# A change to a kernel

A Trainium2 kernel in Tile. Each change is traced through the code before it is run; then its result is given, and at the end why.

## The inputs

From the reference program:

~~~python
D_MODEL = 1024
BATCH = 1
SEQ = 1024
DEPTH = 1
MEM_LEN = 256
D_MIX = D_MODEL
GM_WIDTH = D_MIX // 2
CHUNK = 128
GM_HEAD_DIM = 128
GM_HEADS = GM_WIDTH // GM_HEAD_DIM
SSM_WIDTH = D_MIX // 4
SSM_GROUP = 16
SSM_GROUPS = SSM_WIDTH // SSM_GROUP
SSM_STATE = 64
XA_WIDTH = D_MIX - GM_WIDTH - SSM_WIDTH
XA_HEADS = 4
XA_HEAD_DIM = XA_WIDTH // XA_HEADS
IN_WIDTH = 3 * GM_WIDTH + 2 * SSM_WIDTH + 2 * XA_WIDTH
SPLITS = (GM_WIDTH, 2 * GM_WIDTH, 3 * GM_WIDTH,
          3 * GM_WIDTH + SSM_WIDTH, 3 * GM_WIDTH + 2 * SSM_WIDTH,
          3 * GM_WIDTH + 2 * SSM_WIDTH + XA_WIDTH)
DN_ALPHA = (2 * DEPTH) ** 0.25
DN_BETA = (8 * DEPTH) ** -0.25
LN_EPS = 1e-5
DT_MIN = 0.001
DT_MAX = 0.1
_first_inputs = first_inputs
_narrow_inputs = first_inputs
HEAD_DIM = 64
HG_HEADS = 4
HG_KEY = 64
HG_VAL = 64
SB_HEADS = 6
FOX_HEADS = 6
HG_KW = HG_HEADS * HG_KEY
HG_WIDTH = HG_HEADS * HG_VAL
SB_WIDTH = SB_HEADS * HEAD_DIM
FOX_WIDTH = FOX_HEADS * HEAD_DIM
HG_CHUNK = 64
def setup_inputs(seed=0):
    out = dict(first_inputs(seed))
    for name, value in second_inputs(seed + 1).items():
        if name != "x":
            out[name + "_2"] = value
    for name, value in third_inputs(seed + 2).items():
        if name != "x":
            out[name + "_3"] = value
    return out
def setup_inputs(seed=0):
    import zlib
    import numpy as np
    out = dict(_drawn_inputs(seed))
    spreads = {}
    factors = {}
    for name, (base, spread) in spreads.items():
        noise = np.random.default_rng([zlib.crc32(name.encode()), seed]).standard_normal(out[name].shape)
        drawn = base * np.exp(spread * noise) if base else spread * noise
        out[name] = __import__('jax').numpy.asarray(drawn.astype(out[name].dtype))
    for name, factor in factors.items():
        out[name] = (out[name] * factor).astype(out[name].dtype)
    return out
~~~

## The kernel

This version passes the check below. Parts that the changes do not touch are left out, as marked.

~~~python
import itertools
import math
from contextlib import ExitStack, contextmanager
import numpy as np
import concourse.bass as bass
import concourse.tile as tile
from concourse import act_sets, mybir
F32 = mybir.dt.float32
F32R = mybir.dt.float32r
BF16 = mybir.dt.bfloat16
AF = mybir.ActivationFunctionType
ALU = mybir.AluOpType
# ... lines 13 to 15 left out
P = 128
T = 1024
D = 1024
KT = 8
HF = 512
# ... lines 21 to 25 left out
LINEAR = ("G", "G", "G", "G", "g")
# ... lines 27 to 138 left out
class Norm:
    def __init__(self, row, extra):
        self.xs = [[None, None] for _ in range(KT)]
        self.ms, self.cols = [None, None], [None, None]
        self.rst = OnUse(lambda hf: row(self.cols[hf]))
        self.e2 = OnUse(lambda hf: extra(self.ms[hf]))
class Kern:
    def __init__(self, ctx, tc, d):
        self.tc, self.nc, self.d = tc, tc.nc, d
        nc = self.nc
        self.sb = ctx.enter_context(tc.tile_pool(name="sb", bufs=1, reuse_waits="tile"))
        self.dr = ctx.enter_context(tc.tile_pool(name="dr", bufs=1, space=DRAM))
        self.ctx = ctx
        self.pools = {}
        self.wb = ctx.enter_context(tc.tile_pool(name="wb", bufs=3, reuse_waits="tile"))
        self.pb = ctx.enter_context(tc.tile_pool(name="pb", bufs=1, space=PSUM, reuse_waits="tile"))
        self.wturn = self.turn = 0
        self.bufs = {"X": 16, "S": 32}
        self.pools["S"] = ctx.enter_context(tc.tile_pool(name="sp", bufs=1, reuse_waits="tile"))
        cn = self.sb.tile([P, len(CONSTS), P], F32, tag="cn", name="cn")
# ... lines 159 to 161 left out
        vc = self.sb.tile([P, d["vecs"].shape[1]], F32, tag="vc", name="vc")
        self.cn, self.vc = cn, vc
        self.epsc = {}
        self.idb, self.cau, self.strict = (self.sb.tile([P, P], BF16, name=n) for n in ("idb", "cau", "strict"))
        for m, op in ((self.cau, ALU.is_ge), (self.strict, ALU.is_gt)):
            nc.gpsimd.memset(m, 0.0)
            nc.gpsimd.affine_select(m, m, [[-1, P]], op, NEG, base=0, channel_multiplier=1)
        self.nhalf = self.sb.tile([P, 8], F32, name="nhalf")
        nc.gpsimd.memset(self.nhalf, -0.5)
        self.onesw = self.ones[:, 0:1].to_broadcast([P, HF])
# ... lines 172 to 178 stand in the diff
        nc.sync.dma_start(self.vc, d["vecs"])
        nc.vector.tensor_copy(self.idb, self.ident)
    def v(self, name, i=0):
        o = VECS[name][0] + i
        return self.vc[:, o:o + 1]
    def vs(self, name):
        o, n = VECS[name]
        return self.vc[:, o:o + n]
    def cst(self, val):
        if val not in self.epsc:
            t = self.sb.tile([P, 1], F32, tag=f"cst{len(self.epsc)}", name="cst")
            self.nc.gpsimd.memset(t, val)
            self.epsc[val] = t
        return self.epsc[val]
    def h(self, name, tag="G", dt=F32, shape=(P, HF)):
        return self.pools.get(tag, self.sb).tile(list(shape), dt, tag=tag, bufs=self.bufs[tag], name=name)
    def small(self, name, shape, dt=F32, bufs=2):
        return self.sb.tile(list(shape), dt, tag=f"s_{name}", bufs=bufs, name=name)
    @contextmanager
    def phase(self, name, nw=0, accs=LINEAR, side="left", **banks):
        with ExitStack() as cx:
            self.nw = nw
            if nw:
                self.wx = cx.enter_context(self.tc.tile_pool(name="w" + name, bufs=nw, side=side, reuse_waits="tile"))
            self.px = cx.enter_context(self.tc.tile_pool(name="p" + name, bufs=1, space=PSUM, reuse_waits="tile"))
            self.banks = banks
            self.accs = accs
            yield
# ... lines 207 to 209 left out
    def acc(self):
        self.turn += 1
        return self.pt(self.accs[self.turn % len(self.accs)])
    def load_ln_exp(self, after=None):
        with ExitStack() as cx:
            if after is not None:
                cx.enter_context(self.tc.issue_after(after.ins))
            self.table = self.nc.scalar.add_instruction(mybir.InstLoadActFuncSet(name=self.nc.get_next_instruction_name(), act_func_set_id=LN_EXP_SET))
    def ln(self, out, x, **kw):
        if self.table is None:
# ... lines 220 to 222 left out
    def load_w(self, src, n=1024):
# ... lines 224 to 226 left out
        raw = self.wb.tile([P, KT * P], F32, tag="WR", bufs=2, name="wr")
        hi = pool.tile([P, KT * P], F32R, tag="WH", name="wh")
        lo = pool.tile([P, KT * P], F32R, tag="WL", name="wl")
        dst = raw[:, :n]
        if len(src.shape) == 3:
            dst = dst.rearrange("p (n c) -> p n c", n=src.shape[1])
        nc.sync.dma_start(dst, src)
        nc.scalar.copy(hi[:, :n], raw[:, :n])
# ... lines 235 to 241 left out
    def product(self, w, xs, hf, evict, nk=KT, off=0):
        hi, lo = w
        ps = self.acc()
# ... lines 245 to 249 left out
    def split_w(self, src):
# ... lines 251 to 253 left out
        hi = pool.tile([P, KT * P], F32R, tag="WH", name="wh")[:, :n]
        lo = pool.tile([P, KT * P], F32R, tag="WL", name="wl")[:, :n]
        self.nc.scalar.copy(hi, src)
        self.nc.vector.tensor_tensor(lo, src, hi.bitcast(F32), op=ALU.subtract)
        return hi, lo
    def blocks_of_input(self, pe, x, xf, nm, ha, hb, scale, soon=()):
        nc = self.nc
        V, A = nc.vector, nc.scalar
        B = {n: [None] * 4 for n in ("11", "12", "21", "22", "T1", "T2", "T3", "T4")}
        new = lambda dt=F32: pe.tile([P, HF], dt, tag="E", bufs=24, name="xe")
        def parts(n, k, hf):
            src = x[k][hf]
            hi, lo = (self.h("xs" + c, "S", F32R) for c in "hl") if n in ("11", "21", "22", "T1") else (new(F32R), new(F32R))
            A.copy(hi, src)
            V.tensor_tensor(lo, src, hi.bitcast(F32), op=ALU.subtract)
            B[n][k % 4] = (hi, lo)
        for hf, names in ((ha, ("11", "21")), (hb, ("12", "22"))):
            self.spill(x, xf, hf)
            _, nm.cols[hf] = self.inverse_rms(self.squares(new, [x[k][hf] for k in UPPER]), D, tag="n", bank="o")
            if hf == hb:
                yield B
            for k in UPPER:
                scale(k, hf)
                parts(names[k // 4], k, hf)
            yield B
# ... lines 279 to 284 left out
        yield B
# ... lines 286 to 301 left out
        r1, r2 = (self.wb.tile([P, KT * P], F32, tag="WR", bufs=2, name="wr") for _ in range(2))
        nc.sync.dma_start(r1, src1)
        nc.sync.dma_start(r2, src2)
        lo, hi = slice(0, HF), slice(HF, 2 * HF)
# ... lines 306 to 315 left out
        hi, lo = w
# ... lines 317 to 319 left out
    def block_gemm(self, pool, w, B, out, early=False):
        A = self.nc.scalar
# ... lines 322 to 348 left out
    def plain_gemm(self, w, B, ha, hf, evict, between=None):
        ps = self.pt("G")
# ... lines 351 to 356 left out
    def gemm_steps(self, src, xs, evict, nk=KT, halves=(0, 1)):
        w = self.load_w(src, nk * P)
        for hf in halves:
# ... lines 360 to 384 left out
    def split(self, x, name, scale=None, tag="S", eng="act", shape=(P, HF)):
        nc = self.nc
        hi = self.h(name + "h", tag, F32R, shape)
        lo = self.h(name + "l", tag, F32R, shape)
# ... lines 389 to 407 left out
        ps = self.pt(bank)
# ... lines 409 to 418 left out
    def rows(self, u, heads=1, bank="t", blocks=4):
        tp = self.pt(bank)
# ... lines 421 to 429 left out
        ps = self.pt(tag)
        self.nc.tensor.matmul(ps, self.ones if lhs is None else lhs, x, start=True, stop=True)
        return ps
    def block1(self):
        nc, d, tc = self.nc, self.d, self.tc
        xs = [[None, None] for _ in range(KT)]
# ... lines 436 to 438 left out
        with tc.tile_pool(name="b1", bufs=1, reuse_waits="tile") as p1:
            with self.phase("ba", accs=("G", "G", "g", "o"), G=2, m=2):
                w0 = self.load_w(d["w_in"][12])
                with tc.tile_pool(name="b1r", bufs=1, reuse_waits="tile") as pr:
# ... lines 443 to 458 left out
                with tc.tile_pool(name="ssm", bufs=1, reuse_waits="tile") as pm:
# ... lines 460 to 470 left out
            with self.phase("bb", 1, accs=("g", "o"), s=1, G=2), tc.tile_pool(name="ck", bufs=1, reuse_waits="tile") as pk:
                with tc.tile_pool(name="b1g", bufs=1, reuse_waits="tile") as pgl:
# ... lines 473 to 485 left out
                    kst, vst = self.cross_prep(pk)
# ... lines 487 to 497 left out
                with tc.tile_pool(name="ca", bufs=1, reuse_waits="tile") as pc, tc.tile_pool(name="b1v", bufs=1, reuse_waits="tile") as pv:
# ... lines 499 to 502 left out
                yt = [[None, None] for _ in range(KT)]
# ... lines 504 to 507 left out
    def open_x(self):
        self.xpool = self.tc.tile_pool(name="xp", bufs=1, side="right", reuse_waits="tile")
# ... lines 510 to 534 left out
        pb = self.pt("G")
        nc.tensor.matmul(pb, self.ones[0:1, :], bs, start=True, stop=True)
        bf = bh.rearrange("p h t -> p (h t)")
        nc.vector.scalar_tensor_tensor(bf, pb, 0.5, bf, op0=ALU.mult, op1=ALU.add)
# ... lines 539 to 541 left out
        for hf in range(2):
# ... lines 543 to 575 left out
    def ssm(self, pm, xbd, ybd):
# ... lines 577 to 613 left out
        pl = ts(yv, 1.0 / 8, ALU.mult, 1.0, ALU.add)
# ... lines 615 to 625 left out
        ts(nr, 12582912.0, ALU.subtract, out=nr)
# ... lines 627 to 632 left out
        nc.scalar.activation(s2, r, AF.Sin, scale=0.5)
        nc.scalar.activation(c2t, ab, AF.Sin, scale=-0.5, bias=self.cst(math.pi / 2))
# ... lines 635 to 650 left out
        ts(fim, sg, ALU.mult, out=fim)
# ... lines 652 to 684 left out
        pw = [(cs, sn)]
        for _ in range(9):
            c0, s0 = pw[-1]
# ... lines 688 to 708 left out
        for gb in range(4):
# ... lines 710 to 734 left out
            tp = pm.tile([P, 4, P], F32, tag="tp", name="tp")
# ... lines 736 to 742 left out
            for q in range(2):
                pq = self.pt("t")
# ... lines 745 to 771 left out
            for g in range(4):
                o = py[:, g * P:(g + 1) * P]
                nc.tensor.matmul(o, tp[:, g, :], xg[:, g, :], start=True, stop=False)
                nc.tensor.matmul(o, wb[:, g].rearrange("p t c -> p (t c)"), hs[:, g, :], start=False, stop=True)
            yo = pm.tile([P, 4, P], F32, tag="yo", name="yo")
            nc.scalar.copy(yo.rearrange("p g k -> p (g k)"), py)
            for t in range(8):
                nc.sync.dma_start(ybd[64 * gb:64 * gb + 64, t, :].rearrange("(g c) k -> c g k", c=16), yo[t * 16:(t + 1) * 16])
    def av_out(self, po, odd, out, dens=None):
# ... lines 781 to 783 left out
        nc.scalar.copy(out[r, :], po[b:b + 64, :])
        nc.vector.tensor_tensor(out[r, :], po[r, :], out[r, :], op=ALU.add)
        if dens:
            tp = self.pt("t")
            for j, den in enumerate(dens):
                nc.vector.reciprocal(den, den)
                nc.tensor.transpose(tp[:, j * P:(j + 1) * P], den.to_broadcast([P, P]), self.ident)
            nc.vector.tensor_tensor(out[r, :], out[r, :], tp[r, :], op=ALU.mult)
    def v_stack(self, ps, vst, scale=1.0):
        nc = self.nc
        pv = ps.rearrange("p (h f) -> p h f", f=64)
        for o in range(2):
            a, b = (64, 0) if o else (0, 64)
            src = pv[:, o::2, :]
            hi = vst[:, o::2, a:a + 64]
            nc.scalar.mul(hi, src, scale)
            nc.vector.scalar_tensor_tensor(vst[:, o::2, b:b + 64], src, scale, hi.bitcast(F32), op0=ALU.mult, op1=ALU.subtract)
# ... lines 801 to 806 left out
    def cross_prep(self, pk):
        nc, d = self.nc, self.d
        kst = [pk.tile([P, 2, 256], F32R, tag="kst", bufs=4, name="kst") for _ in range(4)]
        vst = [pk.tile([P, 4, P], F32R, tag="vst", bufs=2, name="vst") for _ in range(2)]
        with self.tc.tile_pool(name="cm", bufs=1, reuse_waits="tile") as pc:
            ms = []
            for q in range(4):
# ... lines 814 to 817 left out
                nc.scalar.copy(hi, raw)
                nc.vector.tensor_tensor(lo, raw, hi.bitcast(F32), op=ALU.subtract)
                ms.append((hi, lo))
            for i in range(2):
# ... lines 822 to 829 left out
                nc.scalar.copy(hi, ps[:, :256])
# ... lines 831 to 835 left out
            for m in range(2):
# ... lines 837 to 846 left out
                vt = vst[m]
                self.v_stack(ps[:, :256], vt)
        return kst, vst
    def cross(self, pc, p1, xs, y, kst, vst):
        nc, d = self.nc, self.d
        for i in range(2):
            def ev(hf, ps):
# ... lines 854 to 859 left out
                for o in range(2):
                    h = 2 * i + o
                    pp = pc.tile([P, 4, 256], F32, tag="pp", bufs=2, name="pp")
                    sp = self.pt("s", (P, 4, 256))
                    for tt in range(4):
                        for j in range(2):
                            nc.tensor.matmul(sp[:, tt, :], qs[o][:, tt * P:(tt + 1) * P], kst[h][:, j, :], start=j == 0, stop=j == 1)
                    if o == 0:
                        self.pump()
                    mx = self.small("mx", (P, 4))
                    nc.vector.tensor_reduce(mx, sp, axis=AX, op=ALU.max, negate=True)
                    den = self.small("den", (P, 4))
                    for tt in range(4):
                        nc.scalar.activation(pp[:, tt, :], sp[:, tt, :], AF.Exp, bias=mx[:, tt:tt + 1], accum_out=den[:, tt:tt + 1])
                    po = self.pt("o")
                    for m in range(2):
                        tp = self.pt("t")
                        for tt in range(4):
                            nc.tensor.transpose(tp[:, tt * P:(tt + 1) * P], pp[:, tt, m * P:(m + 1) * P], self.ident)
                        self.av(pc, tp, vst[m][:, h, :], po, m == 0, m == 1)
                    yo = p1.tile([P, HF], F32, tag="tmp", bufs=3, name="yo")
                    self.av_out(po, o, yo, [den[:, tt:tt + 1] for tt in range(4)])
# ... lines 882 to 896 stand in the diff
        nc, d = self.nc, self.d
        x = [[None, None] for _ in range(KT)]
        w = d["w_out"]
        for hf in range(2):
            acc = pe.tile([P, HF], F32, tag="acc", bufs=2, name="acc")
            for n in range(KT):
# ... lines 903 to 907 left out
                self.gemm(w[n], yt, ev, halves=(hf,))
# ... lines 909 to 912 left out
            if hf:
                nm.rst[0]
# ... lines 915 to 921 left out
            nc.scalar.copy(rstd, self.rows(u, bank="o"))
            for n in range(KT):
                nc.vector.tensor_tensor(x[n][hf], x[n][hf], rstd, op=ALU.mult)
                nc.scalar.activation(x[n][hf], x[n][hf], AF.Identity, scale=self.v("ln_g", n), bias=self.v("ln_b", n))
            after(pe, x, hf)
        return x
    def squares(self, pool, xs):
        nc = self.nc
        acc = [None, None]
        for n, x in enumerate(xs):
# ... lines 932 to 934 left out
            else:
                s = pool.tile([P, HF], F32, tag=f"sqa{o}" if acc[o] is None else "sq", bufs=1 if acc[o] is None else 2, name="sq")
            nc.scalar.activation(s, x, AF.Square)
            if acc[o] is None:
# ... lines 939 to 945 left out
    def close_x(self):
        self.xpool.__exit__(None, None, None)
        del self.pools["X"]
        if self.fpool is not None:
            self.fpool.__exit__(None, None, None)
            self.fpool = None
    def norm_half(self, pool, x, gain, n, hf):
        for k in range(KT):
            n.xs[k][hf] = self.split(x[k][hf], "xs", scale=self.v(gain, k))
        n.ms[hf], n.cols[hf] = self.inverse_rms(self.squares(pool, [x[k][hf] for k in range(KT)]), D, tag="n", bank="o")
    def norm(self):
        def row(u):
            r = self.sb.tile([P, HF], F32, tag="rst", bufs=2, name="rst")
            self.nc.scalar.copy(r, self.rows(u, bank="o"))
            return r
        def extra(ms):
            e = self.small("e2h", (P, 4, 2))
# ... lines 963 to 965 left out
    def spill(self, x, xd, hf):
        for k in range(KT):
            self.nc.sync.dma_start(xd[k * P:(k + 1) * P, hf * HF:(hf + 1) * HF], x[k][hf])
    def block2_start(self, nm):
        self.yd = self.dr.tile([D, T], F32, name="yd")
        self.hd = {}
        for a in ("s", "f"):
            self.hd[a] = dict(q=self.dr.tile([6, P, T], F32, name="q" + a), k=self.dr.tile([6, 2, 64, T], F32, name="k" + a),
                              v=self.dr.tile([P, KT, 6, P], F32, name="v" + a))
        with self.tc.tile_pool(name="b2s", bufs=1, reuse_waits="tile") as p:
            for _ in self.prep(p, nm, "s", (0,)):
                pass
            nm.rst[1]
    def prep(self, p, nm, a, halves):
        name, n = {"s": ("sb", 8), "f": ("fox", 17)}[a]
        late = [[], []]
# ... lines 982 to 992 stand in the diff
        cw = self.dr.tile([6, 2, T], F32, name="cw")
        if True:
            with self.phase("m2", accs=("g", "o"), s=2), tc.tile_pool(name="b2", bufs=1, side="right", reuse_waits="tile") as p2, tc.tile_pool(name="hv", bufs=1, side="right", reuse_waits="tile") as pv:
                xs, rst = nm.xs, nm.rst
                vt = self.hgrn_values(pv, xs, nm.cols)
                def rest():
                    yield from self.prep(p2, nm, "s", (1,))
                    yield from self.fox_gates(p2, xs, rst, cw)
                    yield from self.prep(p2, nm, "f", (0, 1))
                self.side = rest()
                with tc.tile_pool(name="hg", bufs=1, reuse_waits="tile") as ph:
                    self.hgrn(ph, xs, rst, vt, yd)
                self.drain()
            self.open_x()
# ... lines 1007 to 1014 stand in the diff
                for k in (5, 6, 7):
                    self.load_rows(po, yd, yt, (k,))
        x2 = self.ffn2(w, xd, yt, x2, nm3, after)
        return x2
    def ffn2(self, w, xd, yt, x2, nm3, after):
        nc, d, tc = self.nc, self.d, self.tc
        V, A = nc.vector, nc.scalar
        nm = self.norm()
        ha, hb = 1, 0
        xf = self.dr.tile([D, T], F32, name="xf")
        hd = {n: self.dr.tile([16, P, HF], F32, name="h" + n) for n in ("11", "21", "22", "T1", "T2", "T3", "T4")}
        rows = {}
        with self.phase("f2", 1, G=4), tc.tile_pool(name="fe", bufs=1, reuse_waits="tile") as pe, tc.tile_pool(name="fa", bufs=1, reuse_waits="tile") as pa:
            def act(hf, ps, t=None):
                z = pa.tile([P, HF], F32, tag="fa", bufs=13, name="fa")
                if t is not None:
                    V.tensor_tensor(z, ps, t, op=ALU.add)
                V.scalar_tensor_tensor(z, ps if t is None else z, 0.0, nm.rst[hf], op0=ALU.max, op1=ALU.mult)
                A.activation(z, z, AF.Square)
                return z
            def hidden(p, h):
                t3, t2, t4 = (pa.tile([P, HF], F32, tag="fa", bufs=13, name="ft") for _ in range(3))
# ... lines 1037 to 1040 left out
                for n, z in (("11", h["11"]), ("T1", h["12"]), ("21", h["21"]), ("T2", t2), ("22", h["22"]), ("T3", t3), ("T4", t4)):
                    nc.sync.dma_start(hd[n][p], z)
            steps = self.blocks_of_input(pe, x2, xf, nm, ha, hb, lambda k, hf: A.mul(x2[k][hf], x2[k][hf], self.v("norm2_g", k)))
# ... lines 1044 to 1049 left out
            for _ in self.out_part(w, xd, yt, x2, (5, 6, 7), (ha,)):
                pass
            B = next(steps)
            for _ in self.out_part(w, xd, yt, x2, (5, 6, 7), (hb,)):
# ... lines 1054 to 1056 left out
            for _ in range(3):
                next(steps)
# ... lines 1059 to 1061 left out
            next(steps)
            with self.behind(60):
                hidden(0, h[0])
                next(steps)
                hidden(1, h[1])
            self.close_x()
            self.fpool = tc.tile_pool(name="fp", bufs=1, side="right", reuse_waits="tile")
            fp = self.fpool.__enter__()
            with tc.tile_pool(name="ff", bufs=1, side="right", reuse_waits="tile") as pf:
# ... lines 1071 to 1083 left out
        with self.phase("g2", 0, G=4):
            with tc.tile_pool(name="fd", bufs=1, reuse_waits="tile") as pd:
# ... lines 1086 to 1089 left out
                self.block_down(pd, fp, d["w_ff2"], hd, x, load_x, (range(0, 8), range(8, 16)), 16, ha, hb, 8, 4, rows)
            with tc.tile_pool(name="n2", bufs=1, reuse_waits="tile") as pn:
                for hf in (hb, ha):
                    if hf == ha:
                        nm3.rst[hb]
                    after(pn, x, hf)
        return x
    def ffn3(self, w, xd, yt, x):
        nc, d, tc = self.nc, self.d, self.tc
        V, A = nc.vector, nc.scalar
        nm = self.norm()
# ... lines 1101 to 1104 left out
        hd = {n: self.dr.tile([nf, P, HF], F32, name="g" + n) for n in ("11", "21", "22", "T1", "T2", "T3", "T4")}
        rows = {}
        with self.phase("f3", 1, G=4), tc.tile_pool(name="fe3", bufs=1, reuse_waits="tile") as pe, tc.tile_pool(name="f3", bufs=1, reuse_waits="tile") as pf:
            def scale(k, hf):
                V.scalar_tensor_tensor(x[k][hf], x[k][hf], self.v("norm_ffn_g", k), nm.rst[hf], op0=ALU.mult, op1=ALU.mult)
            steps = self.blocks_of_input(pe, x, xf, nm, ha, hb, scale, (7,))
            def plain(j, part, hf, between=None):
                self.plain_gemm(wts[j][part], B, ha, hf, lambda ps: A.copy(z[j][part][:, zs(hf)], ps), between)
            pair = lambda f: [self.load_w(d["w_up"][22 * part + f]) for part in range(2)]
            def finish(f, z):
# ... lines 1115 to 1119 left out
                for hf in (ha, hb):
                    th = pf.tile([P, HF], F32, tag="fth", bufs=1, name="fth")
                    self.last = A.activation(th, g[:, hs(hf)], AF.Tanh, scale=0.5)
# ... lines 1123 to 1160 left out
            self.fpool = tc.tile_pool(name="fp", bufs=1, side="right", reuse_waits="tile")
            fp = self.fpool.__enter__()
            with tc.tile_pool(name="ff", bufs=1, side="right", reuse_waits="tile") as p2:
# ... lines 1164 to 1188 left out
        with self.phase("g3", 0, G=4), tc.tile_pool(name="fd3", bufs=1, reuse_waits="tile") as pd:
# ... lines 1190 to 1195 left out
    def block_down(self, pd, fp, w, hd, x, load_x, groups, half, ha, hb, nb, nfp, have):
        nc = self.nc
        V, A = nc.vector, nc.scalar
        lo, hi = slice(0, HF), slice(HF, 2 * HF)
        rows = lambda k: w[k * P:(k + 1) * P, :]
        for grp in groups:
# ... lines 1202 to 1205 left out
                raw = self.wb.tile([P, 2 * HF], F32, tag="WR", bufs=2, name="hr")
# ... lines 1207 to 1233 left out
            if load_x is not None:
                later += [lambda: load_r1(need[n1:]), lambda f=load_x: f(0, ha)]
            later += [lambda kk=kk: load_r2(kk) for kk in two]
            if load_x is not None:
# ... lines 1238 to 1252 left out
            for n, make, into, set_, first, final in (("11", lambda k: r1[k][:, lo], (0, ha), "a", True, False), ("21", lambda k: r2[k][:, lo], (0, ha), "c", True, True),
# ... lines 1254 to 1262 left out
                for j in range(0, len(ks), 2):
# ... lines 1264 to 1269 left out
                    for o, k in enumerate(kk):
                        src = make(k)
                        wh, wl = self.h("wph", "S", F32R), self.h("wpl", "S", F32R)
                        A.copy(wh, src)
# ... lines 1274 to 1285 left out
        for n, hf in order:
# ... lines 1287 to 1291 left out
    def load_rows(self, po, yd, yt, ks, halves=(0, 1)):
        for hf in halves:
            for k in ks:
                t = po.tile([P, HF], F32, tag="yr", bufs=2, name="yr")
                self.nc.sync.dma_start(t, yd[k * P:(k + 1) * P, hf * HF:(hf + 1) * HF])
                yt[k][hf] = self.split(t, "yt")
    def row_pairs(self, po, w, xd, yd, yt, x, pairs):
        for wait, ks in pairs:
            yield from range(wait)
            self.load_rows(po, yd, yt, ks)
            yield from self.out_part(w, xd, yt, x, ks)
    def out_part(self, w, xd, yt, x, ks, halves=(0, 1)):
        nc = self.nc
        per = KT // len(ks)
        for n in UPPER:
            if n % per == 0:
                wt = self.load_w(w[n:n + per, :, ks[0] * P:(ks[-1] + 1) * P].rearrange("n p c -> p n c"), per * len(ks) * P)
            for hf in halves:
                if x[n][hf] is None:
                    x[n][hf] = self.h("x", "X")
                    nc.sync.dma_start(x[n][hf], xd[n * P:(n + 1) * P, hf * HF:(hf + 1) * HF])
            def ev(hf, ps):
                nc.vector.tensor_tensor(x[n][hf], x[n][hf], ps, op=ALU.add)
            for hf in halves:
                self.product(wt, [yt[k] for k in ks], hf, ev, len(ks), n % per * len(ks))
                yield
    def qk_prep(self, p, nm, nt, gain, dst, is_q, halves, late, scales):
        nc = self.nc
        gn = self.v(gain)
        if is_q:
            gn = self.small(gain, (P, 1), bufs=1)
            nc.vector.tensor_scalar(gn, self.v(gain), 0.125, None, op0=ALU.mult)
        f = lambda n, dt=F32, bufs=1: p.tile([P, HF], dt, tag=n, bufs=bufs, name=n)
        for i in range(3):
            def store(hf, hi, lo, i=i):
                c = slice(hf * HF, (hf + 1) * HF)
                for o in range(2):
                    s = slice(64 * o, 64 * o + 64)
                    for j, z in enumerate((hi, lo)):
                        u = dst["q"][2 * i + o, 64 * j:64 * j + 64, c] if is_q else dst["k"][2 * i + o, j, :, c]
                        nc.sync.dma_start(u, z.bitcast(F32)[s])
            def ev(hf, ps, i=i, store=store):
                sq = f("pw", bufs=6)
                nc.scalar.activation(sq, ps, AF.Square)
                if scales is not None:
                    hi, lo = f("pw", F32R, 6), f("pw", F32R, 6)
                    nc.scalar.mul(hi, ps, gn)
                    nc.vector.scalar_tensor_tensor(lo, ps, gn, hi.bitcast(F32), op0=ALU.mult, op1=ALU.subtract)
# ... lines 1340 to 1352 stand in the diff
                    nc.vector.scalar_tensor_tensor(t, t, gn, self.rows(u, 2), op0=ALU.mult, op1=ALU.mult)
                    hi, lo = f("pw", F32R, 6), f("pw", F32R, 6)
                    nc.scalar.copy(hi, t)
                    nc.gpsimd.tensor_tensor(lo, t, hi.bitcast(F32), op=ALU.subtract)
                    store(hf, hi, lo)
                late[0].append(mean)
            w = self.load_w(self.d["w_in_2"][nt + i])
            for hf in halves:
                self.product(w, nm.xs, hf, ev)
                self.tick(late, 1)
                yield
    @staticmethod
    def tick(late, keep):
        if late[1]:
            late[1].pop(0)()
        if len(late[0]) > keep:
            f = late[0].pop(0)()
            if f is not None:
                late[1].append(f)
    def tok_gemm_steps(self, xs, wt, n, per, evict):
        nc = self.nc
        for hf in range(2):
            for tt in range(4):
                ps = self.acc()
                o = ps[:, :n]
                s = slice(tt * P, (tt + 1) * P)
                for k in range(KT):
                    xh, xl = xs[k][hf]
                    wh, wl = wt[k // per]
                    c = slice((k % per) * n, (k % per) * n + n)
                    nc.tensor.matmul(o, xh[:, s], wh[:, c], start=k == 0, stop=False)
                    nc.tensor.matmul(o, xh[:, s], wl[:, c], start=False, stop=False)
# ... lines 1385 to 1396 stand in the diff
                v = p.tile([P, 4, 2, P], F32R, tag="vv", bufs=2, name="vv")
                for o in range(2):
                    a, b = (64, 0) if o else (0, 64)
                    src = tp.rearrange("p (j o f) -> p j o f", o=2, f=64)[:, :, o, :]
                    hi = v[:, :, o, a:a + 64]
                    nc.scalar.copy(hi, src)
                    nc.vector.tensor_tensor(v[:, :, o, b:b + 64], src, hi.bitcast(F32), op=ALU.subtract)
                nc.sync.dma_start(dst[:, 4 * hf:4 * hf + 4, 2 * i:2 * i + 2, :], v.bitcast(F32))
            for _ in self.gemm_steps(self.d["w_in_2"][nt + i], xs, ev, halves=halves):
                self.tick(late, 0)
                yield
    def fox_gates(self, p, xs, rst, out):
        nc, d = self.nc, self.d
# ... lines 1410 to 1417 stand in the diff
            nc.scalar.activation(a[:6], a[:6], AF.Exp, scale=-1.0)
            self.ln(a[:6], a[:6], bias=1.0)
            nc.vector.scalar_tensor_tensor(f[:6], f[:6], 0.0, a[:6], op0=ALU.min, op1=ALU.subtract)
            c = p.tile([6, HF], F32, tag="fc", bufs=2, name="fc")
            nc.vector.tensor_tensor_scan(c, self.onesw[:6, :], f[:6], last[0], ALU.mult, ALU.add)
            last[0] = c[:, HF - 1:HF]
# ... lines 1424 to 1429 left out
        yield from self.gemm_steps(d["w_ff_2"], xs, ev)
    @staticmethod
# ... lines 1432 to 1440 left out
    def causal_head(self, pl, pa, src, h, yd, row, fox):
        nc = self.nc
        qs = []
        for hf in range(2):
# ... lines 1445 to 1448 left out
        for j in range(2):
            k = pl.tile([P, T], F32R, tag="k", bufs=4, name="k")
            f = k.bitcast(F32)
            nc.sync.dma_start(f[0:64], src["k"][h, j])
            if fox is None or j == 0:
                nc.sync.dma_start(f[64:128], src["k"][h, j])
            else:
                nc.sync.dma_start(f[64:66], fox[h])
            kk.append(k)
        rows = P
        if fox is not None:
            qa, rows = [], 66
            for hf in range(2):
                q = pl.tile([P, HF], F32R, tag="q2", bufs=2, name="q2")
# ... lines 1463 to 1466 left out
        vst = pl.tile([P, KT, P], F32R, tag="vst", bufs=2, name="vst")
        nc.sync.dma_start(vst.bitcast(F32), src["v"][:, :, h, :])
        parts = []
        for hf in range(2):
            pps, dens = [], []
            parts.append((pps, dens))
            for j in range(4 * hf, 4 * hf + 4):
                w = (j + 1) * P
                sp = self.pt("s", (P, T))
                for c0 in range(0, w, HF):
                    c = slice(c0, min(w, c0 + HF))
                    t = slice((j % 4) * P, (j % 4 + 1) * P)
                    for i, (q, r) in enumerate(((qs[hf], P), (qa[hf], rows))):
# ... lines 1480 to 1489 stand in the diff
                    nc.vector.tensor_reduce(mx, sp[:, :w], axis=AX, op=ALU.max, negate=True)
                    self.last = nc.scalar.activation(pp[:, :w], sp[:, :w], AF.Exp, bias=mx, accum_out=den)
                    dens.append(den)
                pps.append(pp)
                if j % 4 == 3:
                    self.pump()
            yield
        for hf, (pps, dens) in enumerate(parts):
            po = self.pt("o")
            ns = 4 * hf + 4
            for s in range(ns):
                j0 = max(0, s - 4 * hf)
# ... lines 1502 to 1521 stand in the diff
        def evv(hf, tt, ps):
            self.nc.scalar.mul(vt[:, 4 * hf + tt, :], ps, rtc[hf][:, tt:tt + 1])
        for _ in self.tok_gemm_steps(xs, wt, 256, 4, evv):
            pass
        return vt
    def hgrn(self, ph, xs, rst, vt, yd):
        nc, d = self.nc, self.d
        V, A = nc.vector, nc.scalar
# ... lines 1530 to 1536 left out
        lg = self.vs("lb")
        nl = [self.small(f"lb{i}", (P, 2), bufs=1) for i in range(4)]
# ... lines 1539 to 1554 left out
        for i in range(2):
            q, k, b = f4("hq"), f4("hk"), f4("hb")
            def evq(hf, ps):
                V.tensor_tensor(q[:, hf * HF:(hf + 1) * HF], ps, rst[hf], op=ALU.mult)
            self.gemm(d["w_in_2"][i], xs, evq)
            def evf(hf, ps):
                c = slice(hf * HF, (hf + 1) * HF)
                f, l, g, sp = f2("hf1"), f2("hf2"), f2("hfy"), f2("hft")
                V.tensor_tensor(f, ps, rst[hf], op=ALU.mult)
                A.activation(l, f, AF.Abs)
                A.activation(l, l, AF.Exp, scale=-1.0)
                self.ln(l, l, bias=1.0)
                A.activation(g, f, AF.Abs, bias=nl0[:, i:i + 1])
                A.activation(g, g, AF.Exp, scale=-1.0)
                self.ln(g, g, bias=1.0)
                V.scalar_tensor_tensor(sp, f, 0.0, l, op0=ALU.max, op1=ALU.add)
                V.scalar_tensor_tensor(f, f, 0.0, l, op0=ALU.min, op1=ALU.subtract)
                V.tensor_scalar(l, sp, -1.0, l0[:, i:i + 1], op0=ALU.mult, op1=ALU.add)
                V.tensor_tensor(f, f, l, op=ALU.max)
                V.tensor_tensor(f, f, g, op=ALU.add)
                A.activation(sp, sp, AF.Exp, scale=-1.0)
                V.tensor_scalar(k[:, c], sp, om[:, i:i + 1], None, op0=ALU.mult)
# ... lines 1577 to 1579 left out
            def evg(hf, ps):
                x, t = f2("hgs", 2), f2("hf1")
                V.tensor_tensor(t, ps, rst[hf], op=ALU.mult)
                A.activation(x, t, AF.Abs)
                A.activation(x, x, AF.Exp, scale=-1.0)
                self.ln(x, x, bias=1.0)
# ... lines 1586 to 1592 left out
            qe, ke, kT = f4("qe"), f4("hd", 2), f4("kT")
# ... lines 1594 to 1598 left out
            eb = self.small("ebend", (P, KT))
            A.activation(eb, bend.rearrange("p n o -> p (n o)"), AF.Exp)
            st = []
            s_prev = ph.tile([P, P], F32, tag="S", bufs=9, name="S")
            nc.gpsimd.memset(s_prev, 0.0)
            st.append(s_prev)
            for hf in range(2):
                tp = self.pt("t")
                for c in range(4):
                    nc.tensor.transpose(tp[:, c * P:(c + 1) * P], ke[:, (4 * hf + c) * P:(4 * hf + c + 1) * P], self.ident)
                A.copy(kT[:, hf * HF:(hf + 1) * HF], tp)
# ... lines 1610 to 1615 left out
                    s_new = ph.tile([P, P], F32, tag="S", bufs=9, name="S")
# ... lines 1617 to 1621 left out
            at = ph.tile([P, KT, 2, P], F32, tag="at", bufs=1, name="at")
# ... lines 1623 to 1655 left out
            for hf in range(2):
                po = self.pt("t")
# ... lines 1658 to 1672 left out
    def conv3(self, out, z, w, i, bias=None):
# ... lines 1674 to 1685 left out
    def block3(self, x, nm, xd, out):
        nc, d, tc = self.nc, self.d, self.tc
        V, A = nc.vector, nc.scalar
        yd = self.dr.tile([D, T], F32, name="yd3")
# ... lines 1690 to 1696 left out
        with tc.tile_pool(name="b3", bufs=1, side="right", reuse_waits="tile") as p3:
            with self.phase("l3", 1, side="right", G=4):
                xs, rst, e2 = nm.xs, nm.rst, []
# ... lines 1700 to 1704 left out
                with tc.tile_pool(name="lat", bufs=1, reuse_waits="tile") as pl:
# ... lines 1706 to 1709 left out
        yt = [[None, None] for _ in range(KT)]
        x = [[None, None] for _ in range(KT)]
        w = d["w_o"]
        with self.phase("m3", accs=("g",), s=2), tc.tile_pool(name="a3", bufs=1, reuse_waits="tile") as pa, tc.tile_pool(name="op", bufs=1, reuse_waits="tile") as po:
# ... lines 1714 to 1720 left out
        with self.phase("e3", 2, G=4), tc.tile_pool(name="n3", bufs=1, reuse_waits="tile") as pn, tc.tile_pool(name="op", bufs=1, reuse_waits="tile") as po, tc.tile_pool(name="e3h", bufs=1, reuse_waits="tile") as ph, tc.tile_pool(name="e3", bufs=1, reuse_waits="tile") as pg:
# ... lines 1722 to 1728 left out
                    lo = ph.tile([P, HF], F32R, tag="pl", bufs=2, name="pl")
# ... lines 1730 to 1825 left out
    def latents(self, pl, xs, rst, e2, qd, kd, krd, vd):
        nc, d = self.nc, self.d
        V, A = nc.vector, nc.scalar
# ... lines 1829 to 1842 left out
        def lat(tiles, gain):
# ... lines 1844 to 1849 left out
            sp = [[None, None] for _ in range(n)]
# ... lines 1851 to 1880 left out
        sp, rho, rc = lat((14,), "kv_g")
# ... lines 1882 to 1891 left out
        for hf in range(2):
# ... lines 1893 to 1927 left out
    def mla_head(self, pa, h, qd, kd, krd, vd, yd):
# ... lines 1929 to 1936 left out
        vst = pa.tile([P, KT, P], F32R, tag="vst", bufs=2, name="vst")
        nc.sync.dma_start(vst.bitcast(F32), vd[:, :, h, :])
        for hf in range(2):
# ... lines 1940 to 1945 left out
        for hf in range(2):
            pps, dens = [], []
            parts.append((pps, dens))
            for j in range(4):
                sp = self.pt("s", (P, T))
# ... lines 1951 to 1957 left out
                pp = pa.tile([P, T], F32, tag="pp", bufs=8, name="pp")
# ... lines 1959 to 1964 left out
        for hf, (pps, dens) in enumerate(parts):
            po = self.pt("o")
            for s in range(KT):
                tp = self.pt("t")
# ... lines 1969 to 1975 left out
def tile_kernel(ctx, tc, d, out):
    kb = Kern(ctx, tc, d)
    yt = kb.block1()
# ... lines 1979 to 1986 left out
    with kb.phase("be", 3, G=4), tc.tile_pool(name="b1e", bufs=1, reuse_waits="tile") as pe:
# ... lines 1988 to 2007 left out
~~~

## The check

Each version is built for the chip and then run in the instruction-level simulator with its race detector on. The run must end, and the outputs must be finite and agree with the reference within bounds. A version can fail by a data race, a semaphore race, a deadlock, NaN or inf, wrong values, a read of memory that it has not written, or a refusal by the build. The simulator fills memory that was never written with NaN and refuses most reads of bytes that still belong to an earlier tile. Tile gives a tile its slot at its first write; tiles of one tag take their slots in the order in which the code first writes them, while other ready work may be reordered; a deadlock over slots is found when the kernel is built. The race detector takes semaphore waits and drains, with what follows from them, as order. Queue order serves between TensorE's matmuls and transposes, except in the row-tile case below; on another engine it does not order a compute instruction's write after an earlier compute instruction's read, whatever the distance. It also counts as data races, when nothing orders them, two engines on one PSUM bank and 32-partition quadrant, reads included; two matmuls from different row tiles of one tiling mode into one bank and quadrant; and two Pool instructions in which different Q7 cores both read or both write the same 16 partitions, the cores being counted from each operand's start partition. A wait on an engine's compute instruction covers its earlier compute instructions. Most reads of SBUF or PSUM bytes last written under another tensor's name are refused, padding included.

## Change 1, to the kernel above

~~~diff
--- before.py
+++ after.py
@@ -172,7 +172,7 @@
         self.table = None
         self.side = self.fpool = None
         self.defer = DEFER
-        self.scales = None
+        self.ends, self.scales = {}, None
     def load_consts(self):
         nc, d = self.nc, self.d
         nc.sync.dma_start(self.cn, d["consts"].rearrange("p (n f) -> p n f", f=P))
@@ -882,15 +882,19 @@
                     r = slice(64 * o, 64 * o + 64)
                     nc.vector.scalar_tensor_tensor(y[6 + i][hf][r], yo[r], 0.5, y[6 + i][hf][r], op0=ALU.mult, op1=ALU.mult)
             self.gemm(d["w_in"][16 + i], xs, ev)
-    def av(self, pool, tp, vs, po, start, stop, c0=0):
+    def av(self, pool, tp, vs, po, start, stop, c0=0, less=None):
         nc = self.nc
         if pool is None:
             hi, lo = self.h("pth", "S", F32R), self.h("ptl", "S", F32R)
         else:
             hi = pool.tile([P, HF], F32R, tag="pth", bufs=2, name="pth")
             lo = pool.tile([P, HF], F32R, tag="ptl", bufs=2, name="ptl")
-        nc.scalar.copy(hi[:, c0:], tp[:, c0:])
-        nc.vector.tensor_tensor(lo[:, c0:], tp[:, c0:], hi[:, c0:].bitcast(F32), op=ALU.subtract)
+        if less is None:
+            nc.scalar.copy(hi[:, c0:], tp[:, c0:])
+            nc.vector.tensor_tensor(lo[:, c0:], tp[:, c0:], hi[:, c0:].bitcast(F32), op=ALU.subtract)
+        else:
+            nc.scalar.activation(hi[:, c0:], tp[:, c0:], AF.Identity, bias=self.cst(-less))
+            nc.vector.scalar_tensor_tensor(lo[:, c0:], tp[:, c0:], -less, hi[:, c0:].bitcast(F32), op0=ALU.add, op1=ALU.subtract)
         nc.tensor.matmul(po[:, c0:], vs, hi[:, c0:], start=start, stop=False)
         nc.tensor.matmul(po[:, c0:], vs, lo[:, c0:], start=False, stop=stop)
     def block1_end(self, pe, yt, nm, after):
@@ -982,11 +986,11 @@
         scales = None
         if a == "s":
             if self.scales is None:
-                self.scales = self.sb.tile([P, 2, 2, 3, 8], F32, name="scales")
+                self.scales = self.sb.tile([P, 2, 3, 8], F32, name="scales")
             scales = self.scales
         yield from self.qk_prep(p, nm, n, name + "_q_g", self.hd[a], True, halves, late, scales)
         yield from self.qk_prep(p, nm, n + 3, name + "_k_g", self.hd[a], False, halves, late, None)
-        yield from self.v_prep(p, nm.xs, nm.rst, n + 6, self.hd[a]["v"], halves, late)
+        yield from self.v_prep(p, nm.xs, nm.rst, n + 6, self.hd[a]["v"], halves, late, a == "s")
     def block2(self, nm, nm3, xd, after):
         nc, d, tc = self.nc, self.d, self.tc
         yd, hd = self.yd, self.hd
@@ -1007,8 +1011,8 @@
             x2 = [[None, None] for _ in range(KT)]
             yt = [[None, None] for _ in range(KT)]
             w = d["w_out_2"]
-            with self.phase("a2", accs=("g",), s=2), tc.tile_pool(name="a2", bufs=1, reuse_waits="tile") as pa, tc.tile_pool(name="op", bufs=1, reuse_waits="tile") as po, tc.tile_pool(name="l2", bufs=1, reuse_waits="tile") as pl:
-                self.side = self.row_pairs(po, w, xd, yd, yt, x2, ((0, (0, 1)), (0, (2, 3, 4))))
+            with self.phase("a2", accs=("g",), s=2), tc.tile_pool(name="l2", bufs=1, reuse_waits="tile") as pl, tc.tile_pool(name="a2", bufs=1, reuse_waits="tile") as pa, tc.tile_pool(name="op", bufs=1, reuse_waits="tile") as po:
+                self.side = self.row_pairs(po, w, xd, yd, yt, x2, ((1, (0, 1)), (0, (2, 3, 4))))
                 self.staggered([self.causal_head(pl, pa, hd["s"], h, yd, 256, None) for h in range(6)])
                 self.staggered([self.causal_head(pl, pa, hd["f"], h, yd, 640, cw) for h in range(6)])
                 self.drain()
@@ -1340,13 +1344,12 @@
                     store(hf, hi, lo)
                     t = None
                 else:
-                    t = f("pq", bufs=3)
+                    t = self.pq(p)[:, :HF]
                     nc.scalar.copy(t, ps)
                 def mean():
                     _, u = self.inverse_rms([sq], 64, heads=2, extra=nm.e2[hf])
                     if t is None:
-                        for n in range(2):
-                            nc.gpsimd.tensor_scalar(scales[:, n, hf, i, :], u, 1.0 - 2 * n, None, op0=ALU.mult)
+                        nc.gpsimd.tensor_scalar(scales[:, hf, i, :], u, -1.0, None, op0=ALU.mult)
                         return None
                     return lambda: rest(u)
                 def rest(u):
@@ -1385,12 +1388,28 @@
                     nc.tensor.matmul(o, xl[:, s], wh[:, c], start=False, stop=k == KT - 1)
                 evict(hf, tt, o)
                 yield
-    def v_prep(self, p, xs, rst, nt, dst, halves, late):
+    @staticmethod
+    def pq(p):
+        return p.tile([P, HF + 1], F32, tag="pq", bufs=3, name="vq")
+    def v_prep(self, p, xs, rst, nt, dst, halves, late, steps):
         nc = self.nc
         for i in range(3):
             def ev(hf, ps):
-                t = p.tile([P, HF], F32, tag="pq", bufs=3, name="vq")
-                nc.vector.tensor_tensor(t, ps, rst[hf], op=ALU.mult)
+                if steps:
+                    z = self.pq(p)
+                    if hf == 0:
+                        nc.gpsimd.memset(z[:, 0:1], 0.0)
+                    else:
+                        nc.gpsimd.tensor_copy(z[:, 0:1], self.ends[i])
+                    nc.vector.tensor_tensor(z[:, 1:], ps, rst[hf], op=ALU.mult)
+                    t = self.pq(p)[:, :HF]
+                    nc.vector.tensor_tensor(t, z[:, :HF], z[:, 1:], op=ALU.subtract)
+                    if hf == 0:
+                        self.ends[i] = self.small(f"vend{i}", (P, 1), bufs=1)
+                        nc.gpsimd.tensor_copy(self.ends[i], z[:, HF:])
+                else:
+                    t = self.pq(p)[:, :HF]
+                    nc.vector.tensor_tensor(t, ps, rst[hf], op=ALU.mult)
                 tp = self.pt("t")
                 for j in range(4):
                     nc.tensor.transpose(tp[:, j * P:(j + 1) * P], t[:, j * P:(j + 1) * P], self.ident)
@@ -1410,8 +1429,9 @@
         out = out.rearrange("h n t -> n h t")
         last = [0.0]
         def ev(hf, ps):
-            f = p.tile([P, HF], F32, tag="pq", bufs=3, name="ff")
+            f = self.pq(p)
             a = p.tile([P, HF], F32, tag="pw", bufs=6, name="fa")
+            f = f[:, :HF]
             nc.vector.tensor_tensor(f[:6], ps[:6], rst[hf][:6], op=ALU.mult)
             nc.vector.tensor_scalar(f[:6], f[:6], self.v("fox_b")[:6], None, op0=ALU.add)
             nc.scalar.activation(a[:6], f[:6], AF.Abs)
@@ -1480,10 +1500,10 @@
                         nc.tensor.matmul(sp[:, c], q[:r, t], kk[i][:r, c], start=i == 0, stop=i == 1)
                         if i == 0 and c0 + HF >= w:
                             nc.tensor.matmul(sp[:, w - P:w], self.idb, self.strict if fox is None else self.cau, start=False, stop=False)
-                pp = pa.tile([P, HF * (hf + 1)], F32, tag=f"pp{hf}", bufs=4 + hf, name="pp")
+                pp = pa.tile([P, HF * (hf + 1)], F32, tag=f"pp{hf}", bufs=5 + hf, name="pp")
                 if fox is None:
                     c = j % 4 * 2 + h % 2
-                    self.stick(pa, sp, pp, w, *(self.scales[:, n, hf, h // 2, c:c + 1] for n in range(2)))
+                    self.stick(sp, pp, w, self.scales[:, hf, h // 2, c:c + 1])
                 else:
                     mx = self.small("fmx", (P, 1), bufs=12)
                     den = self.small("fden", (P, 1), bufs=12)
@@ -1502,20 +1522,17 @@
                 tp = self.pt("t")
                 for j in range(j0, 4):
                     nc.tensor.transpose(tp[:, j * P:(j + 1) * P], pps[j][:, s * P:(s + 1) * P], self.ident)
-                self.av(pa, tp, vst[:, s, :], po, s == 0, s == ns - 1, j0 * P)
+                self.av(pa, tp, vst[:, s, :], po, s == 0, s == ns - 1, j0 * P, 1.0 if fox is None else None)
             yo = pa.tile([P, HF], F32, tag="yo", bufs=1, name="yo")
             self.av_out(po, odd, yo, dens)
             nc.sync.dma_start(yd[row + 64 * h:row + 64 * h + 64, hf * HF:(hf + 1) * HF], yo[64 * odd:64 * odd + 64])
             yield
-    def stick(self, pa, z, pp, w, scale, minus):
-        nc = self.nc
-        r = pa.tile([P, T + 8], F32, tag="se", bufs=3, name="se")
-        nc.scalar.activation(r[:, :w], z[:, :w], AF.Sigmoid, scale=minus)
-        nc.scalar.activation(pp[:, :w], z[:, :w], AF.Sigmoid, scale=scale)
-        nc.gpsimd.memset(r[:, w:w + 1], 1.0)
-        c = r[:, :w][:, ::-1]
+    def stick(self, z, pp, w, minus):
+        nc = self.nc
+        c = pp[:, :w]
+        nc.scalar.activation(c, z[:, :w], AF.Sigmoid, scale=minus)
+        c = c[:, ::-1]
         nc.vector.tensor_tensor_scan(c, c, self.onesw[:, 0:1].to_broadcast([P, w]), 1.0, ALU.mult, ALU.mult)
-        nc.gpsimd.tensor_tensor(pp[:, :w], pp[:, :w], r[:, 1:w + 1], op=ALU.mult)
     def hgrn_values(self, p, xs, rtc):
         vt = p.tile([P, KT, 256], F32, name="vt")
         wt = [self.load_w(self.d["w_hi"][i]) for i in range(2)]
~~~

### Trace

1. Hunks in order.
- `__init__`: adds the dict `self.ends`.
- `av`: new `less`. The copy becomes Identity with bias `cst(-less)`, and the subtract becomes `scalar_tensor_tensor` with -less.
- `prep`: `scales` goes from [P,2,2,3,8] to [P,2,3,8]; `v_prep` gets `a == "s"`.
- `block2`: pool `l2` is opened before `a2` and `op`; the first wait of `row_pairs` is 1.
- `qk_prep`: the k copy goes into `self.pq(p)[:, :HF]`, tag "pq", bufs 3; one scale is written instead of two.
- `pq`: tile [P, 513]. `v_prep` with steps takes two "pq" tiles per `ev`, and `ends[i]` under tag `s_vend{i}`.
- `fox_gates`: `f` comes from `pq`.
- `causal_head`: `pp` bufs 5+hf, `stick` without `pa`, `av` with less 1.0.
- `stick`: one Sigmoid and an in-place reversed scan; tag "se" and the Pool multiply are gone.

2. Algebra. Let R[s] be the product of sigmoid(-z) over u >= s, with R[w] = 1. The old weight is sigmoid(z[s])·R[s+1] = R[s+1] − R[s]. The new sum is over (R[s]−1)·(v[s−1]−v[s]) with v[−1] = 0. The differences sum to −v[w−1], so the −1 term gives +v[w−1], and summation by parts returns the old sum. Where the strict mask makes z very negative, R stays 1 and R−1 is 0, so columns skipped through `j0` lose nothing. The formula is right.

3. Half boundary. At hf=0, `z[:, 0:1]` is 0 and `z[:, 1:]` holds v[0..511]; `z[:, HF:]` is column 512, which is v[511], and goes to `ends[i]`. At hf=1, `z[:, 0:1]` is v[511] and `t[:, 0]` is v[511]−v[512]. `block2_start` runs halves (0,) before `rest()` runs (1,), so `ends[i]` is written first, under its own name, in `self.sb`. Each Pool copy handles the same 128 partitions on both sides, so no Q7 core reads another core's partitions. Closed.

4. Scales. `u` goes to `scales[:, hf, i, :]` times −1.0, and the read is `self.scales[:, hf, h // 2, c:c + 1]` with c = j%4·2 + h%2, at most 7 of 8. `stick` uses it as the `minus` scale of the remaining Sigmoid. The indices agree.

5. `av` operands. ScalarE reads PSUM `tp` with a [P,1] bias. VectorE reads `tp` from PSUM and `hi` from SBUF, which is only one PSUM tensor input, as the Trainium skill's PSUM page requires. hi + lo equals tp−1 up to rounding. Both are legal.

6. `stick`. The Sigmoid writes `pp[:, :w]`; the scan reads and writes the same reversed elements, as the old scan did on `r`. Tile's dependency on `pp` orders it behind the Sigmoid. The transposes read pp columns s·128 with s <= j only, all inside w.

7. Space in a2. `pp` grows by 2048 + 4096 = 6144 bytes per partition, while "se" gives back 3·1032·4 = 12384. `scales` shrinks. This does not grow.

8. How many "pq" tiles are alive at once? This follows `prep("s", (0,))` with one half. `late` is shared by q, k and v.
- q0: late0=[mq0]. q1: mq0 pops. q2: mq1 pops, late0=[mq2]. These take no "pq" tile, since `t = None`.
- k0: t0 written; tick(1) pops mq2, late0=[mk0].
- k1: t1 written; tick pops mk0, late1=[rest0].
- k2: t2 written, so t0, t1, t2 are alive, all three slots. The tick runs rest0, which is the last reader of t0, then mk1; late1=[rest1], late0=[mk2].
- v0: `ev` is called from `gemm_steps`. Before the change it took one tile, in t0's slot: t1, t2, tv, three in all. This matches bufs=3 exactly.

9. v0 after the change. `z = self.pq(p)` is first written by the memset and takes t0's slot. Then `t = self.pq(p)[:, :HF]` is first written by `tensor_tensor(t, z[:, :HF], z[:, 1:])`. z is still being read by that very instruction, t1 waits for rest1, and t2 waits for rest2. Four tiles are alive for three slots. rest1 is issued only by `self.tick(late, 0)` behind v0's `ev`.

10. Can the scheduler rescue this by moving rest1 ahead of the write of `t`? rest1 is `scalar_tensor_tensor(t, t, gn, self.rows(u, 2), ...)`. `rows` has `bank="t"` and takes `tp = self.pt(bank)`. The v `ev` also takes `tp = self.pt("t")`, earlier in the code, and its first write is `nc.tensor.transpose(tp[...], t[...], ...)`. Tiles of one tag are first written in code order, so rest1's PSUM tile cannot be written until v0's `tp` is. The ring is:
- v `t` needs the slot of t1;
- t1 is released by rest1;
- rest1 needs its `rows` tile in bank "t";
- that tile stands behind v0's `tp`;
- v0's `tp` needs v `t`.
More PSUM buffers for "t" do not break it, since it is the order of first writes that binds.

11. What rests on omitted lines? The bodies of `gemm_steps` past its `for hf in halves:` and of `product` are left out. If a yield stood before the product, the tick would run rest1 before `ev`, leaving t2, z and t, which fit. The printed siblings `qk_prep` and `out_part` call `product` and then yield, and the three-slot count of step 8 fits an immediate evict. The body of `pt` is also omitted, but its tag argument is the same in both calls.

12. v1 and later. v0's tick runs rest1 and mk2; v1's `ev` meets only t2 plus its own z and t, three tiles. v2 has even fewer alive. So v0 is the only tight place, and it returns in `prep("s", (1,))`. The fox `prep` takes one tile per v `ev`, as before, and `fox_gates` one.

13. Remaining places. With wait 1, `row_pairs` yields once before loading rows 0 and 1, which only delays it. `cst(-1.0)` makes one more [P,1] tile, memset before its first read.

14. Weighing. The algebra, indices, operands and space close. The slot count for "pq" at the first step of `v_prep` does not: four live tiles in three slots, with the only release tied behind the waiting tile through PSUM tag "t". It does not depend on timing, and the build would find it as a deadlock over slots. The doubt left is a yield placed before the product in the unseen lines.

Verdict before the run: it deadlocks (chance of passing: 15 in 100).

### Result

The version deadlocked.

~~~text
DeadlockException: Deadlock detected!
Tile qs_7346 (needed by I-7347, InstDMACopy from kernel.py::1466) is waiting for a slot of tag 'S' of pool 'sp' (bufs=32); all of that tag's slots are held by xsh_3565, xsh_3569, xsh_3573, xsh_3577, xsh_3581, xsh_3585, xsh_3589, xsh_3593, xsh_3991, xsh_3995, xsh_3999, xsh_4003, xsh_4007, xsh_4011, xsh_4015, xsh_4019, xsl_3566, xsl_3570, xsl_3574, xsl_3578, xsl_3582, xsl_3586, xsl_3590, xsl_3594, xsl_3992, xsl_3996, xsl_4000, xsl_4004, xsl_4008, xsl_4012, xsl_4016, xsl_4020.
Tile vq_4405 (needed by I-4406, InstTensorTensor from kernel.py::1406) is waiting for a slot of tag 'pq' of pool 'b2s' (bufs=3); all of that tag's slots are held by vq_4300, vq_4344, vq_4402.
Tile ps_g_4900 (needed by I-4901, InstMatmult from kernel.py::239) is waiting for a slot of tag 'g' of pool 'pb' (bufs=1); all of that tag's slots are held by ps_g_4842.
Tile ps_o_4944 (needed by I-4945, InstMatmult from kernel.py::239) is waiting for a slot of tag 'o' of pool 'pb' (bufs=1); all of that tag's slots are held by ps_o_4868.
Tile wh_5204 (needed by I-5207, InstTensorCopy from kernel.py::234) is waiting for a slot of tag 'WH' of pool 'wb' (bufs=3); all of that tag's slots are held by wh_4895, wh_4989, wh_5159.
Tile wr_5324 (needed by I-5327, InstDMACopy from kernel.py::233) is waiting for a slot of tag 'WR' of pool 'wb' (bufs=2); all of that tag's slots are held by wr_5203, wr_5269.
If the tiles on a line above must be live at the same time, raise bufs= for their tag or give some of them another tag.
  line 2020, in kernel: with tile.TileContext(nc) as tc:
~~~

## Trying a fix

Steps 8 to 10 found it: `vq_4300` and `vq_4344` are k1 and k2, `vq_4402` is `z`, and `vq_4405` is the fourth tile, `t`, for three "pq" slots. The difference tile needs another tag; "pw" has six slots and the right shape already.

~~~diff
--- before.py
+++ after.py
@@ -1403,5 +1403,5 @@
                         nc.gpsimd.tensor_copy(z[:, 0:1], self.ends[i])
                     nc.vector.tensor_tensor(z[:, 1:], ps, rst[hf], op=ALU.mult)
-                    t = self.pq(p)[:, :HF]
+                    t = p.tile([P, HF], F32, tag="pw", bufs=6, name="vd")
                     nc.vector.tensor_tensor(t, z[:, :HF], z[:, 1:], op=ALU.subtract)
                     if hf == 0:
~~~

At v0 "pq" holds k1, k2 and `z`, exactly three. Of the "pw" tiles only the square of k2 still awaits code after `ev`; rest0 and both earlier means are issued, so `t` gets a slot. No space is added. The remaining risk is a fault hidden behind the deadlock, in the later pools or the `stick` path, or in rounding; it looks moderate. Chance of passing: 83 in 100.

The patched version passed the check.

The run confirms that the draw of the difference from "pq" caused the deadlock, and that the six "pw" slots suffice; the patched version was not run on a chip. The patch cures the fault and keeps the change whole. It gives up slack in "pw", which the squares and the hi and lo parts also use. That `vq_4300` and `vq_4344` are k1 and k2 is a likely reading, since the message prints no block index. Both passes of `prep` with "s" run the mended line.

## Why change 1 failed

The rule is the check's: a tile takes its slot at its first write, and tiles of one tag are first written in code order. A slot is free again only after the last use, read or write, of the tile in it, and here a deferred `rest` that comes after the blocked `ev` makes that use. Before the change `v_prep` drew a single "pq" tile at that point, so the three slots were just enough.

On a chip. The build stops while the instructions are being ordered, so no program exists and nothing reaches a chip.

The trace in hindsight. Steps 8 to 10 decided it, and the three holders in the message match their count. Step 11 rested on left-out lines; the deadlock shows that no earlier release came to the rescue there. The PSUM "t" link of step 10 stays likely, since no "t" tile is in the message. The algebra, the carry over the half boundary and the scale indices of steps 2 to 4 are supported by the patched version, which keeps all three and passed with values inside the bounds.

To carry over. When an eviction callback starts drawing a second tile of a tag shared with deferred readers, run the deferral queue by hand and count the live tiles at the first call after the producer changes. Then check whether the releasing instruction draws any tile that must be first written after the blocked one.
